# A change to a kernel

A Trainium2 kernel in raw Bass. Each change is traced through the code before it is run; then its result is given, and at the end why.

## The inputs

From the reference program:

~~~python
D_MODEL = 1024
BATCH = 1
SEQ = 256
DEPTH = 2
GRID_W = 64
N_MIXERS = 2
NA_HEADS = 16
NA_HEAD_DIM = D_MODEL // NA_HEADS
NA_KH = 8
NA_KW = 16
DA_HEADS = 8
DA_HEAD_DIM = D_MODEL // (2 * DA_HEADS)
Q_BLOCK = 128
T5_BUCKETS = 32
T5_MAX_DIST = 128
D_FF = 2816
CONV_WIDTH = 3
PLE_DIM = 256
N_NORMS = 5
N_A_LAYERS = (DEPTH + 1) // 2
N_B_LAYERS = DEPTH // 2
EPS = 1e-6
DEPTH_2 = 1
HG_HEADS = 4
HG_KDIM = 128
HG_VDIM = 128
HG_FDIM = HG_HEADS * HG_KDIM
HG_WIDTH = HG_HEADS * HG_VDIM
CHUNK = 64
MLA_HEADS = 4
Q_LORA = 256
KV_LORA = 128
NOPE_DIM = 128
ROPE_DIM = 64
V_DIM = 128
QK_DIM = NOPE_DIM + ROPE_DIM
MLA_WIDTH = MLA_HEADS * V_DIM
QBLOCK = 128
ROPE_THETA = 10000.0
MIX_WIDTH = HG_WIDTH + MLA_WIDTH
IN_SIZES = (HG_FDIM, HG_FDIM, HG_WIDTH, HG_WIDTH, Q_LORA, KV_LORA, ROPE_DIM)
IN_WIDTH = sum(IN_SIZES)
_drawn_inputs = setup_inputs
def setup_inputs(seed=0):
    out = dict(first_inputs(seed))
    for name, value in second_inputs(seed + 1).items():
        if name != "x":
            out[name + "_2"] = value
    return out
def setup_inputs(seed=0):
    import zlib
    import numpy as np
    out = dict(_drawn_inputs(seed))
    spreads = {}
    factors = {'ffn_conv_b': 3.507,
     'ln_ffn1_2': 8.0,
     'ln_mix_2': 6.291,
     'hg_out_norm_2': 26.36,
     'q_a_norm_2': 8.0,
     'kv_a_norm_2': 24.4,
     'ln_ffn2_2': 27.742,
     'ln_ple_2': 64.0,
     'ln_final_2': 8.238,
     'p_2': 3.441,
     'w_ple_gate_2': 5.162,
     'w_ple_proj_2': 3.444}
    for name, (base, spread) in spreads.items():
        noise = np.random.default_rng([zlib.crc32(name.encode()), seed]).standard_normal(out[name].shape)
        drawn = base * np.exp(spread * noise) if base else spread * noise
        out[name] = __import__('jax').numpy.asarray(drawn.astype(out[name].dtype))
    for name, factor in factors.items():
        out[name] = (out[name] * factor).astype(out[name].dtype)
    return out
~~~

## The kernel

This version passes the check below. Parts that the changes do not touch are left out, as marked.

~~~python
from contextlib import ExitStack
import math
import numpy as np
import concourse.bass as bass
from concourse import mybir
ALU = mybir.AluOpType
ACT = mybir.ActivationFunctionType
F32 = mybir.dt.float32
F32R = mybir.dt.float32r
I32 = mybir.dt.int32
AX = mybir.AxisListType
P = 128
S = 256
T = S // P
D = 1024
KT = D // P
# ... lines 17 to 39 left out
LEVELS = [64, 32, 16, 8, 4]
QUAD, CROSS = 5, 6
# ... lines 42 to 55 left out
def plan(w):
# ... lines 57 to 64 left out
    cols = [0, 0]
# ... lines 66 to 111 left out
    for ph, kind in enumerate(PHASES):
# ... lines 113 to 119 left out
        if kind in ("na", "da"):
# ... lines 121 to 124 left out
            for name in BANK_ORDER[ph].split():
                if name == "n1":
                    norm_stage(ph, 1)
                elif name == "taps":
                    stage("taps", 1)
                elif name[0] == "o":
# ... lines 131 to 136 left out
                elif name[0] in "cTV":
# ... lines 138 to 151 left out
        elif kind in ("ffn", "glu"):
# ... lines 153 to 159 left out
            elif ph == 6:
# ... lines 161 to 173 left out
        elif kind == "ple":
# ... lines 175 to 180 left out
        else:
# ... lines 182 to 222 left out
            for i in range(1, QUAD + 1):
# ... lines 224 to 238 left out
def two_blocks(nc, w, out):
# ... lines 240 to 242 left out
    with ctx:
# ... lines 244 to 247 left out
        acc = ctx.enter_context(nc.psum_tensor("acc", [P, 4, BANK], F32))
# ... lines 249 to 263 left out
        ident = sb("ident", [P, P])
# ... lines 265 to 310 left out
        qk = [z(2048, 3072) if i in (0, 1, 3, QUAD) else z(8192, 9216) for i in range(CROSS + 1)]
# ... lines 312 to 341 left out
        xn_ready, x_ready = sem("xn_ready"), sem("x_ready")
# ... lines 343 to 390 left out
        seen = (slice(0, S), slice(S, S + P))
# ... lines 392 to 405 left out
        def bank(g, a=None):
# ... lines 407 to 420 left out
        def output_half(ph, q, t, j):
            src = bank(G[f"o{ph}.{q}"] + t)[:, j * 256:j * 256 + 256].rearrange("p (a b) -> p a b", a=2)
            k = 2 * j if q == 0 else 4 + 2 * j
            return backwards(src), slice(k, k + 2), slice(t * P, (t + 1) * P)
# ... lines 425 to 432 left out
        rows = [(w["norm_g"][l, i], KT) for l in range(2) for i in (0, 2, 4)]
        rows += [(w[k][0], KT) for k in ("ln_ffn1_2", "ln_mix_2", "ln_ffn2_2", "ln_ple_2")]
        rows += [(w["q_a_norm_2"][0], 2), (w["kv_a_norm_2"][0], 1), (w["da_subln_g"][0], 1)]
        starts = [sum(n for _, n in rows[:i]) for i in range(len(rows))]
        def early_rows(eng):
            for (src, n), at in zip(rows[1:7], starts[1:7]):
                eng.dma_start(vrow[at:at + n, :], src.rearrange("(r p) -> r p", p=P)).then_inc(rows_loaded, 16)
        def late_rows(eng):
            for (src, n), at in zip(rows[7:], starts[7:]):
# ... lines 442 to 459 left out
        def _(sp):
# ... lines 461 to 489 left out
            for i, (t, q) in enumerate(((0, 0), (0, 1), (1, 1))):
                half = slice(q * 512, (q + 1) * 512)
# ... lines 492 to 495 left out
        def _(pool):
# ... lines 497 to 531 left out
            link(pool.memset(ident[:, :], 0.0))
            select(ident[:, :], 1.0, [(0, [[-1, P]], 1, ALU.not_equal)], ident_ready)
# ... lines 534 to 579 left out
            for ph in range(1, 10):
                powers(f"pre{ph}.1")
# ... lines 582 to 587 left out
                if ph == 7:
                    powers("ckv1")
                    def fall(i):
                        m = LEVELS[i]
# ... lines 592 to 602 left out
                    for i, m in list(enumerate(LEVELS))[1:]:
# ... lines 604 to 608 left out
                    select(lmask[:, QUAD, :].rearrange("p (b r) -> p b r", r=4), 0,
# ... lines 610 to 615 left out
                    for i in range(2, len(LEVELS)):
# ... lines 617 to 620 left out
                    pool.wait_ge(qk_ready, QUAD - 1)
                    pool.tensor_tensor(dec[QUAD % 2].rearrange("p (b r) -> p b r", r=4), bv, over(quad_ends, 4), ALU.subtract)\
# ... lines 623 to 634 left out
        def _(act):
# ... lines 636 to 645 left out
            def feed_half(i):
                n = fed[0]
                size = slabs[n][1] * slabs[n][2] // 2
                half = slice(i * size, (i + 1) * size)
# ... lines 650 to 660 left out
            def tile_parts(ph, t, steps=range(8)):
                if ph < 10:
                    for i in steps:
                        if i >= 2:
                            act.wait_ge(part_ready, H[f"n{ph}.{t}"] - 8 + i - 1)
                        elif (ph, t) in ACC_TURN:
                            act.wait_ge(turn_full, 2 * ACC_TURN.index((ph, t)) + i + 1)
                        else:
                            full(act, G[f"n{ph}.{t}"] + i)
                        k = split_order(ph)[i]
                        split(hT_hi[:, k, t * P:(t + 1) * P], turned_block(ph, t, i), gains_of(ph, k))
            def pre(ph, t, qs=None):
                quarters = ph and PHASES[ph - 1] == "ple" and t == 1
                for q in range(3 if quarters else 2) if qs is None else qs:
                    if q == 1 and quarters:
                        act.wait_ge(x_quarter, ple_index(ph - 1) + 1)
                    elif ph:
                        act.wait_ge(x_ready, 4 * (ph - 1) + 2 * t + min(q, 1) + 1)
                    elif q == 0:
                        act.wait_ge(x_loaded[t], 16)
                    cs = slice(256 + q * 256, 512 + q * 256) if q and quarters else slice(q * 512, (q + 1) * 512)
                    square_sum((pp if ph == 10 else xn)[:, t, cs], x[:, t, cs], E[f"pre{ph}.{t}"][1] + q, 1.0 / 32)
            def post(ph, t, qs=range(2)):
                for q in qs:
                    if ph in ACC:
                        act.wait_ge(acc_full, ACC[ph] + 2 * t + q + 1)
                    else:
                        act.wait_ge(down_done, B[f"down{ph}"] + FT - 1 + 2 * t + q)
                    scale = 1.0 / 32
                    if ph in UNSCALED:
                        i, c = E[f"pre{ph}.{t}"]
                        act.wait_ge(rstd_done, i + 1)
                        scale = rstd[:, c:c + 1]
                    square_sum(junk[:, 2 * t + q, :], acc[:, 2 * t + q, :], E[f"post{ph}.{t}"][1] + q, scale)
            def gates(ph, n):
                i, c = E[f"pre{ph}.{n // 2 if n < 4 else 1}"]
                act.wait_ge(rstd_done, i + 1)
                act.wait_ge(acc_full, ACC[ph] + n + 1)
                dst, src = gate_piece(n)
                act.activation(dst, src, ACT.Sigmoid, scale=rstd[:, c:c + 1]).then_inc(sig_done, 1)
            def attention_end(ph):
                b = B[f"wo{ph}"]
                feed(b + 5)
                post(ph, 0)
                table(ACT.Gelu_apprx_tanh)
                feed(b + 6)
                pre(ph + 1, 0)
                post(ph, 1, (0,))
                tile_parts(ph + 1, 0, range(4))
                post(ph, 1, (1,))
                tile_parts(ph + 1, 0, range(4, 8))
                pre(ph + 1, 1, (0,))
                tile_parts(ph + 1, 1, range(4))
                pre(ph + 1, 1, (1,))
                tile_parts(ph + 1, 1, range(4, 8))
            def table(func):
                act.activation(spare[:, :], ident[:, 0:1], func)
            def scales_out(ph):
                act.wait_ge(scales_full, UNSCALED.index(ph) + 1)
                act.activation(rb7 if ph == 7 else rb, acc[:, 0, 0:S], ACT.Copy).then_inc(scales_ready, 1)
            def gated_end(ph):
                if ph + 1 in UNSCALED:
                    gated_end_unscaled(ph)
                    return
                b = B[ph] + 1
                if ph == 2:
                    gates(2, 1)
                    feed(b + 6)
                    pre(3, 0)
                    gates(2, 2)
                    gates(2, 3)
                    tile_parts(3, 0, range(2))
                    pre(3, 1, (0,))
                    tile_parts(3, 0, range(2, 4))
                    pre(3, 1, (1,))
                    gates(2, 4)
                    tile_parts(3, 0, range(4, 6))
                    pre(3, 1, (2,))
                    tile_parts(3, 0, range(6, 8))
                    feed(b + 7)
                    tile_parts(3, 1)
                    return
                gates(ph, 1)
                pre(ph + 1, 0)
                feed(b + 6)
                gates(ph, 2)
                gates(ph, 3)
                tile_parts(ph + 1, 0, range(2))
                pre(ph + 1, 1, (0,))
                tile_parts(ph + 1, 0, range(2, 4))
                gates(ph, 4)
                tile_parts(ph + 1, 0, range(4, 6))
                pre(ph + 1, 1, (1, 2))
                tile_parts(ph + 1, 0, range(6, 8))
                feed(b + 7 if ph < 9 else 0)
                tile_parts(ph + 1, 1)
            def gated_end_unscaled(ph):
                b = B[ph] + 1
                gates(ph, 1)
                feed(b + 6)
                gates(ph, 2)
                tile_parts(ph + 1, 0, range(6))
                gates(ph, 3)
                tile_parts(ph + 1, 0, range(6, 8))
                pre(ph + 1, 0)
                gates(ph, 4)
                pre(ph + 1, 1)
                tile_parts(ph + 1, 1)
                feed(b + 7)
                table(ACT.Silu)
            def mixer_end():
                b = B["wo7"]
                feed(b + 7)
                tile_parts(8, 0)
                pre(8, 0)
                pre(8, 1)
                tile_parts(8, 1)
            def evac(g, dst, src, func=ACT.Copy):
                full(act, g)
                act.activation(dst, src, func).then_inc(bank_free[g % WORK], 1)
            def exps(ph, u, n, slot, maps, sc=sc):
                act.wait_ge(max_done, units_before[ph] + u + 1)
                for i in range(2 * maps):
                    if ph == 0:
                        tile = sc0[:, slot + i // 2, (i % 2) * P:(i % 2) * P + P]
                    else:
                        tile = sc[:, slot + i // 2, (i % 2) * S:(i % 2) * S + S]
                    act.activation(tile, tile, ACT.Exp, bias=stat[:, u % 4, i:i + 1],
                                   accum_out=rsum[:, u % 4, i:i + 1]).then_inc(exp_done, 1)
            def unit_exps(ph, u):
                exps(ph, u, UNITS, 2 * (u % 2), 2)
            def weights_turned(ph, u):
                if u >= 2:
                    full(act, G[f"V{ph}.{u - 2}"])
                g = G[f"T{ph}.{u}"]
                evac(g, pts[:, u % 2, :], bank(g))
            def head_squares(ph, u):
                head_sums(ph, u)
                head_out(ph, u)
            def head_sums(ph, u):
# ... lines 801 to 969 left out
            def ffn(ph, kind):
                b, c0, d0 = B[ph], B[f"tiles{ph}"], B[f"down{ph}"]
                feed(b + 3)
                for c in range(FT):
# ... lines 974 to 981 left out
                    elif c < FT - 1:
# ... lines 983 to 990 left out
                    elif c == FT - 1:
# ... lines 992 to 998 left out
                    elif c == FT - 1:
# ... lines 1000 to 1004 left out
                if ple_next(ph):
# ... lines 1006 to 1015 left out
                    for t in range(T):
                        pre(ph + 1, t)
# ... lines 1018 to 1020 left out
                else:
                    tile_parts(ph + 1, 0)
                    for t in range(T):
                        pre(ph + 1, t)
            def gains(src, n):
                act.dma_start(gb[:, 0:n], bass.AP(src.tensor, src.offset, [[0, P], [1, n]])).then_inc(gb_loaded, 16)
            def mixer(b):
# ... lines 1028 to 1048 left out
                def decay(i):
                    m = LEVELS[i]
# ... lines 1051 to 1118 left out
                act.wait_ge(dec_in, QUAD + 1)
                full(act, G["lev3"] + 1)
                act.activation(qk[QUAD], dec[QUAD % 2], ACT.Exp, scale=-1.0)
                act.activation(dec[QUAD % 2], dec[QUAD % 2], ACT.Exp).then_inc(dec_done, 1)
# ... lines 1123 to 1140 left out
            act.dma_start(vrow[0:KT, :], rows[0][0].rearrange("(r p) -> r p", p=P)).then_inc(first_row, 16)
# ... lines 1142 to 1144 left out
            pre(0, 0)
            high_half(0)
            pre(0, 1, (0,))
            evacuated(act, G["vec"])
            tile_parts(0, 0, range(4))
            pre(0, 1, (1,))
# ... lines 1151 to 1170 left out
            for ph, kind in enumerate(PHASES):
# ... lines 1172 to 1181 left out
                elif kind in ("ffn", "glu"):
                    ffn(ph, kind)
                elif kind == "mix":
# ... lines 1185 to 1195 left out
        def _(dve):
# ... lines 1197 to 1218 left out
            def slices(n):
                return slice(0, n), slice(n, 2 * n)
# ... lines 1221 to 1228 left out
            def tile_parts(ph, t, steps=range(8)):
                if ph < 10:
                    for i in steps:
                        k, tile = split_order(ph)[i], slice(t * P, (t + 1) * P)
                        split(hT_lo[:, k, tile], turned_block(ph, t, i), hT_hi[:, k, tile],
                              H[f"n{ph}.{t}"] - 8 + i + 1, gains_of(ph, k))
            def normed(ph, t):
                if f"n{ph}.{t}" in X:
                    i, c = E[f"pre{ph}.{t}"]
                    dve.wait_ge(rstd_done, i + 1)
                    for q in range(2):
                        half = slice(q * 512, (q + 1) * 512)
                        dve.tensor_scalar(xn[:, t, half], x[:, t, half], rstd[:, c:c + 1], None, ALU.mult)\
                            .then_inc(xn_ready, 1)
            def post_scaled(ph, t, qs=range(2)):
# ... lines 1244 to 1247 left out
                for q in qs:
                    dve.wait_ge(sq_done, EV[i][2] - 1 + q)
                    half = slice(q * 512, (q + 1) * 512)
                    if ph in UNSCALED:
                        r = E[f"pre{ph}.{t}"][1]
# ... lines 1253 to 1259 left out
            def post_added(ph, t):
# ... lines 1261 to 1264 left out
                for q in range(2):
                    half = slice(q * 512, (q + 1) * 512)
# ... lines 1267 to 1270 left out
                post_added(ph, t)
            def add_gated(ph, n):
                t, c = (n // 2, slice((n % 2) * 512, (n % 2) * 512 + 512)) if n < 3 else (1, slice(256 * n - 256, 256 * n))
                dve.wait_ge(sig_done, 5 * ple_index(ph) + n + 1)
                link(dve.tensor_tensor(xn[:, t, c], xn[:, t, c], pp[:, t, c], ALU.mult))
                dve.tensor_tensor(x[:, t, c], x[:, t, c], xn[:, t, c], ALU.add)\
                    .then_inc(x_quarter if n == 3 else x_ready, 1)
            def add(t, q):
                dve.wait_ge(acc_full, ACC[7] + 2 * t + q + 1)
                xv = x[:, t, q * 512:(q + 1) * 512]
                dve.tensor_tensor(xv, acc[:, 2 * t + q, :], xv, ALU.add).then_inc(x_ready, 1)
            def attention_end(ph):
                b = B[f"wo{ph}"]
                feed(b + 5)
                post(ph, 0)
                if ph == 3:
                    feed_half(0)
                post_scaled(ph, 1, (0,))
                tile_parts(ph + 1, 0, range(4))
                post_scaled(ph, 1, (1,))
                tile_parts(ph + 1, 0, range(4, 6))
                post_added(ph, 1)
                tile_parts(ph + 1, 0, range(6, 8))
                tile_parts(ph + 1, 1)
                if ph == 3:
                    feed_half(1)
            def first_rows_out():
                i, c = E["pre10.0"]
                dve.wait_ge(rstd_done, i + 1)
                dve.wait_ge(gb_loaded, 16 * 6)
                for q in range(2):
                    half = slice(q * 512, (q + 1) * 512)
                    dve.scalar_tensor_tensor(out=xn[:, 0, half], in0=x[:, 0, half], scalar=rstd[:, c:c + 1],
                                             in1=gb[:, half], op0=ALU.mult, op1=ALU.mult).then_inc(out_ready, 1)
            def scaled_columns(c0, c1):
                if c0 == 512:
                    dve.wait_ge(x_quarter, 3)
                else:
                    dve.wait_ge(x_ready, 4 * 9 + 3 + (c0 > 512))
                dve.tensor_tensor(xn[:, 1, c0:c1], x[:, 1, c0:c1], gb[:, c0:c1], ALU.mult).then_inc(out_scaled, 1)
            def gated_end_unscaled(ph):
                b = B[ph] + 1
                feed(b + 5)
                add_gated(ph, 0)
                add_gated(ph, 1)
                feed(b + 6)
                tile_parts(ph + 1, 0)
                add_gated(ph, 2)
                add_gated(ph, 3)
                add_gated(ph, 4)
                tile_parts(ph + 1, 1)
                feed(b + 7)
            def gated_end(ph):
                if ph + 1 in UNSCALED:
                    gated_end_unscaled(ph)
                    return
                b = B[ph] + 1
                if ph == 2:
                    feed(b + 5)
                    add_gated(2, 0)
                    add_gated(2, 1)
                    feed(b + 6)
                    normed(3, 0)
                    add_gated(2, 2)
                    add_gated(2, 3)
                    tile_parts(3, 0, range(4))
                    add_gated(2, 4)
                    tile_parts(3, 0, range(4, 8))
                    normed(3, 1)
                    tile_parts(3, 1)
                    return
                add_gated(ph, 0)
                add_gated(ph, 1)
                feed(b + 5)
                normed(ph + 1, 0)
                feed(b + 6)
                add_gated(ph, 2)
                if ph == 9:
                    first_rows_out()
                tile_parts(ph + 1, 0, range(2))
                add_gated(ph, 3)
                if ph == 9:
                    scaled_columns(0, 512)
                    scaled_columns(512, 768)
                tile_parts(ph + 1, 0, range(2, 4))
                add_gated(ph, 4)
                if ph == 9:
                    scaled_columns(768, D)
                tile_parts(ph + 1, 0, range(4, 8))
                normed(ph + 1, 1)
                tile_parts(ph + 1, 1)
            def mixer_end():
                b = B["wo7"]
                feed(b + 5)
                add(0, 0)
                feed(b + 6)
                add(0, 1)
                add(1, 0)
                tile_parts(8, 0, range(5))
                add(1, 1)
                tile_parts(8, 0, range(5, 8))
                feed(b + 7)
                tile_parts(8, 1)
            def expand(u):
                dve.wait_ge(rpb_loaded if u < 4 else late_rpb_loaded, 256)
                if u == 0:
                    dve.wait_ge(wmask_ready, 1)
                m = wmask[:, :]
                for j in range(2):
                    src = near_rows[:, 2 * (u % 4) + j, :, :]
                    ins = dve.tensor_tensor(near[:, u % 2, j, :].rearrange("p (a c r) -> p a c r", a=2, r=4),
                                            bass.AP(src.tensor, src.offset, [src.ap[0], [125, 2], [1, 32], [RPB_W, 4]]),
                                            bass.AP(m.tensor, m.offset, [m.ap[0], [32, 2], [1, 32], [0, 4]]), ALU.add)
                ins.then_inc(table_ready, 1)
            def scores(ph, u):
                u0, base, slot = units_before[ph], score_bank(u), 2 * (u % 2)
                dve.wait_ge(s_full, u0 + u + 1)
                if u >= 2:
                    full(dve, last(ph, "T", u - 2))
                if ph == 0:
                    dve.wait_ge(table_ready, u + 1)
                if ph == 0:
                    ins = dve.scalar_tensor_tensor(out=sc0[:, slot:slot + 2, :], in0=acc[:, base:base + 2, 0:S],
                                                   scalar=0.125, in1=near[:, u % 2, :, :], op0=ALU.mult, op1=ALU.add)
                else:
                    for j in range(2):
                        ins = dve.scalar_tensor_tensor(out=sc[:, slot + j, :].rearrange("p (a b) -> p a b", a=2),
                                                       in0=acc[:, base + j, :].rearrange("p (a b) -> p a b", a=2),
                                                       scalar=0.125, in1=window2(bias[:, u, :]), op0=ALU.mult, op1=ALU.add)
                ins.then_inc(s_free, 1)
# ... lines 1401 to 1555 left out
            def ffn(ph, kind):
# ... lines 1557 to 1562 left out
                for c in range(FT):
# ... lines 1564 to 1604 left out
                    if kind == "glu" and c == 2:
                        for t in range(T):
                            i, r = E[f"pre{ph}.{t}"]
# ... lines 1608 to 1627 left out
                elif ph == 6:
# ... lines 1629 to 1640 left out
            def mixer(b):
# ... lines 1642 to 1674 left out
                def keyed(i):
                    m = LEVELS[i]
# ... lines 1677 to 1682 left out
                def gather(i):
                    for q in range(2):
# ... lines 1685 to 1691 left out
                        if i == QUAD:
# ... lines 1693 to 1697 left out
                        n, r = P // (2 * LEVELS[i]), LEVELS[i]
                        m = lmask[:, i, r:P]
                        to = A[:, 4 * q:4 * q + 4, r:P]
                        dve.copy_predicated(bass.AP(to.tensor, to.offset, [to.ap[0], [P, 4], [2 * r, n], [1, r]]),
# ... lines 1702 to 1722 left out
                for i in range(3):
                    for t in range(T):
                        tile = slice(t * P, (t + 1) * P)
# ... lines 1726 to 1754 left out
                for t in range(T):
                    tile = slice(t * P, (t + 1) * P)
# ... lines 1757 to 1762 left out
                dve.wait_ge(dec_done, QUAD + 1)
                dve.tensor_tensor(qk[QUAD], qk[QUAD], hk.rearrange("p h t -> p (h t)"), ALU.mult)
                dve.tensor_tensor(dec[QUAD % 2], dec[QUAD % 2], hq.rearrange("p h t -> p (h t)"), ALU.mult).then_inc(qk_ready, 1)
# ... lines 1766 to 1770 left out
                gather(QUAD)
# ... lines 1772 to 1786 left out
                for t in range(T):
                    tile = slice(t * P, (t + 1) * P)
# ... lines 1789 to 1827 left out
            low_half(0)
            tile_parts(0, 0, range(4))
            low_half(1)
            tile_parts(0, 0, range(4, 8))
            normed(0, 1)
            low_half(2)
            low_half(3)
            tile_parts(0, 1)
            fed[0] = FIRST
            feed(3)
            lambdas()
            rotary()
            feed(4)
            def taps_out():
                dve.wait_ge(lam_exp, 1)
                link(dve.tensor_tensor(lamc[:, 2:3], lame[:, 1:2], lame[:, 0:1], ALU.subtract))
                dve.tensor_scalar(lamc[:, 3:4], lamc[:, 2:3], LAMBDA_INIT, None, ALU.subtract)
                g = G["taps"]
                full(dve, g)
                dve.tensor_copy(convT[:, :, :], bank(g)[:, 0:2 * N_CONV].rearrange("p (l c) -> p l c", l=2))
                dve.tensor_copy(vecT[:, N_EARLY:N_VEC], bank(g)[:, 2 * N_CONV:2 * N_CONV + N_VEC - N_EARLY])
                dve.tensor_copy(vecT[:, KT:N_EARLY], bank(g)[:, 2 * N_CONV + N_VEC - N_EARLY + KT:2 * N_CONV + N_VEC])\
                    .then_inc(bank_free[g % WORK], 1)
                evacuated(dve, g)
                dve.tensor_scalar(subg[:, :], vecT[:, G_SUBLN:G_SUBLN + 1], 1.0 - LAMBDA_INIT, None, ALU.mult)
            for ph, kind in enumerate(PHASES):
                b = B[ph]
                if kind in ("na", "da"):
                    if kind == "na":
                        attention0()
                    else:
                        dve.wait_ge(bias_dma, 16 * DA_HEADS)
                        attention3()
                    attention_end(ph)
                elif kind in ("ffn", "glu"):
                    ffn(ph, kind)
                elif kind == "mix":
                    mixer(b)
                    mixer_end()
                else:
                    gated_end(ph)
            i, c = E["pre10.1"]
            dve.wait_ge(rstd_done, i + 1)
            dve.wait_ge(out_scaled, 3)
            dve.tensor_scalar(xn[:, 1, 512:D], xn[:, 1, 512:D], rstd[:, c:c + 1], None, ALU.mult).then_inc(out_ready, 1)
        @block.tensor
        def _(pe):
            def product3(dst, stationary, moving, first, last):
                pe.matmul(dst, stationary[0], moving[0], start=first, stop=False)
                pe.matmul(dst, stationary[0], moving[1], start=False, stop=False)
                return pe.matmul(dst, stationary[1], moving[0], start=False, stop=last)
            def slab(n):
                pe.wait_ge(lo_done, n + 1)
                k, c = slabs[n][1:3]
                return [r[:, n % RING, 0:k * c].rearrange("p (k n) -> p k n", k=k) for r in (w_hi, w_lo)]
            def both(pair, *at):
                return [v[at] for v in pair]
            hT, aux = (hT_hi, hT_lo), (aux_hi, aux_lo)
            every = slice(None)
            def cols(i, n=P):
                return slice(i * n, (i + 1) * n)
            def turn(g, blocks):
                b = open_bank(pe, g)
                for i, v in enumerate(blocks):
                    rows, width = v.shape
                    ins = pe.transpose(b[0:width, i * P:i * P + rows], v, ident[0:rows, 0:rows])
                ins.then_inc(bank_full[g % WORK], 1)
            def columns(g, n):
                v, b = slab(n), open_bank(pe, g)
                for c in range(2):
                    for k in range(KT):
                        ins = product3(b[:, cols(c, S)], both(v, every, k, cols(c)), both(hT, every, k, every),
                                       k == 0, k == KT - 1)
                ins.then_inc(bank_full[g % WORK], 1)
            def turn_x(ph, t):
                if ph == 10:
                    return
                if PHASES[ph] == "ple":
                    b = [open_bank(pe, G[f"n{ph}.{t}"] + i) for i in range(2)]
                    for k in range(KT):
                        if k % 4 == 0:
                            pe.wait_ge(x_ready, 4 * (ph - 1) + 2 * t + k // 4 + 1)
                        ins = pe.transpose(b[k % 2][:, cols(k // 2)], x[:, t, cols(k)], ident[:, :])
                        if k >= KT - 2:
                            ins.then_inc(bank_full[(G[f"n{ph}.{t}"] + k % 2) % WORK], 1)
                    return
                for q in range(2):
                    if ph in UNSCALED:
                        whole = PHASES[ph - 1] == "ple" and t == 1
                        if whole:
                            pe.wait_ge(x_quarter, ple_index(ph - 1) + 1)
                        pe.wait_ge(x_ready, 4 * (ph - 1) + 2 * t + (2 if whole else q + 1))
                        src = x
                    else:
                        pe.wait_ge(xn_ready, X[f"n{ph}.{t}"] - 1 + q)
                        src = xn
                    b = acc[:, 2 * t + q, :]
                    for i in range(4):
                        ins = pe.transpose(b[:, cols(i)], src[:, t, cols(4 * q + i)], ident[:, :])
                    ins.then_inc(turn_full, 1)
            def turn_scales(ph):
                for t in range(T):
                    i, c = E[f"pre{ph}.{t}"]
                    pe.wait_ge(rstd_done, i + 1)
                    ins = pe.transpose(acc[:, 0, cols(t)], over(rstd[:, c], P), ident[:, :])
                ins.then_inc(scales_full, 1)
            def keep_busy(n):
                for _ in range(n):
                    pe.matmul(work[:, WORK - 1, 0:P], ident[:, :], ident[:, :], start=True, stop=True)
            def turn_taps():
                pe.wait_ge(taps_loaded, 16 * 4)
                g = G["taps"]
                d = open_bank(pe, g)
                for l in range(2):
                    pe.transpose(d[:, l * N_CONV:(l + 1) * N_CONV], crow[0:N_CONV, l, :],
                                 ident[0:N_CONV, 0:N_CONV])
                n = N_VEC - N_EARLY
                pe.wait_ge(late_rows_loaded, 16 * 6)
                pe.transpose(d[:, 2 * N_CONV:2 * N_CONV + n], wrow[0:n, :], ident[0:n, 0:n])
                pe.wait_ge(rows_loaded, 16 * 6)
                ins = pe.transpose(d[:, 2 * N_CONV + n:2 * N_CONV + N_VEC], vrow[0:N_EARLY, :],
                                   ident[0:N_EARLY, 0:N_EARLY])
                ins.then_inc(bank_full[g % WORK], 1)
            def rows(g, n, width):
                for kh in range(2):
                    v = slab(n + kh)
                    for t in range(T):
                        b = open_bank(pe, g + t) if kh == 0 else work[:, (g + t) % WORK, :]
                        for k in range(4):
                            ins = product3(b[:, 0:width], both(hT, every, 4 * kh + k, cols(t)), both(v, every, k, every),
                                           kh == 0 and k == 0, kh == 1 and k == 3)
                        if kh == 1:
                            ins.then_inc(bank_full[(g + t) % WORK], 1)
                        elif t == 1:
                            ins.then_inc(used, 1)
            def value_rows(ph, half, kh, t, ks=range(4)):
                v, g = slab(B[ph] + VALUE_SLABS[ph][half] + kh), G[f"v{ph}.{half}.{t}"]
                b = open_bank(pe, g) if kh == 0 else work[:, g % WORK, :]
                for k in ks:
                    if ph == 3 and half == 0:
                        split_done(pe, ph, t, 4 * kh + k)
                    ins = product3(b, both(hT, every, 4 * kh + k, cols(t)), both(v, every, k, every),
                                   kh == 0 and k == 0, kh == 1 and k == 3)
                if ks[-1] < 3:
                    return
                if kh == 1:
                    ins.then_inc(bank_full[g % WORK], 1)
                elif t == 1:
                    ins.then_inc(used, 1)
            def acc_piece(n, t, half, kh, first, last):
                v = slab(n)
                for k in range(4):
                    ins = product3(acc[:, 2 * t + half, :], both(hT, every, 4 * kh + k, cols(t)),
                                   both(v, every, k, every), first and k == 0, last and k == 3)
                return ins
            def gate_pieces(ph, n):
                for t in range(T):
                    for i in range(4 if t == 0 else 2):
                        half, kh = i // 2, i % 2
                        v = slab(n + i)
                        for k in range(4):
# ... lines 1989 to 1994 left out
                        elif t == 1:
# ... lines 1996 to 2000 left out
                for j in range(2):
# ... lines 2002 to 2005 left out
                    for kh in range(2):
# ... lines 2007 to 2014 left out
                        elif j == 1:
# ... lines 2016 to 2023 left out
            def first_rows(t, kh):
# ... lines 2025 to 2046 left out
                elif t == 1:
                    ins.then_inc(used, 1)
            def unit_scores(ph, u):
# ... lines 2050 to 2053 left out
                for a in range(2):
                    for j in range(2):
                        p = slice(j * 64, j * 64 + 64)
# ... lines 2057 to 2062 left out
                if ph == 0:
                    for a, p0 in ((0, 96), (1, 0)):
                        for j in range(2):
                            p = slice(j * 64, j * 64 + 64)
# ... lines 2067 to 2077 left out
            def unit_values(ph, u):
# ... lines 2079 to 2081 left out
                if ph == 0:
                    for t in range(T):
                        evacuated(pe, G[f"v0.{u // 4}.{t}"])
                    for rows, n0, n1 in ((vtok[:, 1, :], 0, 96), (vmid, 96, 160), (vtok[:, 0, :], 160, S)):
                        for j in range(2):
                            c0 = (2 * u + j) * NA_DIM
                            ins = pe.matmul(b[j * NA_DIM:(j + 1) * NA_DIM, n0:n1], rows[:, c0:c0 + NA_DIM],
# ... lines 2089 to 2099 left out
            def output_piece(ph, kh, t, half, ks=range(4)):
# ... lines 2101 to 2104 left out
                for k in ks:
                    if half == 0 and ph == 0:
                        pe.wait_ge(part_ready, H[f"V0.{4 * kh + k}"])
                    elif half == 0 and k % 2 == 0:
# ... lines 2109 to 2115 left out
                elif t == 1:
# ... lines 2117 to 2319 left out
            def mixer(b):
                def tile_rows(g, n, width, t, kh):
                    v = slab(n + kh)
                    d = open_bank(pe, g) if kh == 0 else work[:, g % WORK, :]
                    for k in range(4):
                        split_done(pe, 7, t, 4 * kh + k)
                        ins = product3(d[:, 0:width], both(hT, every, 4 * kh + k, cols(t)), both(v, every, k, every),
                                       kh == 0 and k == 0, kh == 1 and k == 3)
                    if kh == 1:
                        ins.then_inc(bank_full[g % WORK], 1)
                    elif t == 1:
                        ins.then_inc(used, 1)
                def first_latents(part):
                    v = [slab(b + kh) for kh in range(2)]
                    d = open_bank(pe, G["c0"]) if part == 0 else work[:, G["c0"] % WORK, :]
                    for n, k in enumerate(BLOCKS[4 * part:4 * part + 4]):
                        split_done(pe, 7, 0, k)
                        ins = product3(d[:, 0:QLORA + KVLORA + ROPE], both(hT, every, k, cols(0)),
                                       both(v[k // 4], every, k % 4, every), part == 0 and n == 0, part == 1 and n == 3)
                    if part == 1:
                        ins.then_inc(bank_full[G["c0"] % WORK], 1)
                def latents(t, kh):
                    tile_rows(G[f"c{t}"], b, QLORA + KVLORA + ROPE, t, kh)
                def forget(t, kh):
                    tile_rows(G[f"hf{t}"], b + 2, HGW, t, kh)
                def values(t, kh):
                    tile_rows(G["hi"] + t, b + 8, HGW, t, kh)
                def gate_piece(t, kh):
                    v = slab(b + 10 + kh)
                    if kh == 0:
                        pe.wait_ge(s_free, units_before[7] + t + 1)
                    for k in range(4):
                        ins = product3(acc[:, t, :], both(hT, every, 4 * kh + k, cols(t)), both(v, every, k, every),
                                       kh == 0 and k == 0, kh == 1 and k == 3)
                    if kh == 1:
                        ins.then_inc(gate_full, 1)
                    elif t == 1:
                        ins.then_inc(used, 1)
                def scores(pair):
                    heads = (2 * pair, 2 * pair + 1)
                    for a in range(2):
                        n = S - a * P
                        for u in heads:
                            p = slice(64 * (u % 2), 64 * (u % 2) + 64)
                            pe.matmul(acc[:, u, seen[a]], qr[p, pair, cols(1 - a)], kr[p, 0:n], start=True, stop=False)
                        for u in heads:
                            ins = pe.matmul(acc[:, u, seen[a]], qn[:, u, cols(1 - a)], kn[:, u, 0:n],
                                            start=False, stop=True)
                            if a == 1:
                                ins.then_inc(s_full, 1)
                def weights(u):
                    pe.wait_ge(exp_done, exps_before(7) + 2 * (u + 1))
                    turn(G[f"T7.{u}"], [sc7[:, u, cols(i)] for i in range(3)])
                def outputs(u):
                    evacuated(pe, G[f"T7.{u}"])
                    g = G[f"V7.{u}"]
                    d = open_bank(pe, g)
                    for a, k in ((0, 0), (0, 1), (1, 0)):
                        ins = pe.matmul(d[:, cols(a)], pts7[:, u % 2, cols(2 * a + k)], vm[:, k, cols(u)],
                                        start=k == 0, stop=k == 1 - a)
                    ins.then_inc(bank_full[g % WORK], 1)
                def level(i):
                    q, k = [v.rearrange("p (h t) -> p h t", h=4) for v in (dec[i % 2] if i == QUAD else qk[i], qk[i])]
                    ks, qs = (slice(0, 64), slice(64, P)) if i == 0 else (slice(0, P), slice(0, P))
                    pe.wait_ge(qk_ready, i + 1)
                    for j in range(2):
                        g = G[f"lev{i}"] + j
                        d = open_bank(pe, g)
                        for h in range(2):
                            for t in range(T):
                                if 0 < i < QUAD:
                                    late = q[:, 2 * j + h, cols(t)].rearrange("p (b e r) -> p b e r", e=2, r=LEVELS[i])
                                    ins = pe.matmul(d[:, cols(2 * h + t, 64)].rearrange("p (b r) -> p b r", r=LEVELS[i]),
                                                    k[:, 2 * j + h, cols(t)], late[:, :, 1, :], start=True, stop=True)
                                else:
                                    ins = pe.matmul(d[ks, cols(2 * h + t)][:, qs], k[:, 2 * j + h, cols(t)][:, ks],
                                                    q[:, 2 * j + h, cols(t)][:, qs], start=True, stop=True)
                        ins.then_inc(bank_full[g % WORK], 1)
                n = B["wo7"]
                def late_piece(t, half, ks=range(4)):
                    if t == 0 and half == 0:
                        pe.wait_ge(part_ready, H["omla"])
                        pe.wait_ge(gate_read, T)
                        pe.wait_ge(s_free, units_before[7] + MLA_HEADS)
                    v = slab(n + half)
                    for k in ks:
                        ins = product3(acc[:, 2 * t + half, :], both(aux, every, k, cols(t)), both(v, every, k, every),
                                       k == 0, False)
                    if t == 1 and ks[-1] == 3:
                        ins.then_inc(used, 1)
                first_latents(0)
                turn_x(7, 1)
                first_latents(1)
                forget(0, 0)
                forget(0, 1)
                latents(1, 0)
                latents(1, 1)
                forget(1, 0)
                forget(1, 1)
                for t in range(T):
                    evacuated(pe, G[f"c{t}"])
                    turn(G["m"] + t, [cn[:, t, cols(i)] for i in range(3)])
                turn_scales(7)
                columns(G["hq0"], b + 4)
                pe.wait_ge(part_ready, H["m"])
                v = slab(b + 5)
                for t in range(T):
                    for i, (c0, c1) in enumerate(((0, 512), (512, 768))):
                        g = G["q"] + 2 * t + i
                        d = open_bank(pe, g)
                        for k in range(2):
                            ins = product3(d[:, 0:c1 - c0], both(aux, every, k, cols(t)), both(v, every, k, slice(c0, c1)),
                                           k == 0, k == 1)
                        ins.then_inc(bank_full[g % WORK], 1)
                v = slab(b + 6)
                for i in range(2):
                    g = G["kn"] + i
                    d = open_bank(pe, g)
                    for h in range(2):
                        ins = product3(d[:, cols(h, S)], both(v, every, 0, slice((2 * i + h) * 256, (2 * i + h) * 256 + 128)),
                                       both(aux, every, 2, every), True, True)
                    ins.then_inc(bank_full[g % WORK], 1)
                vv = [u[:, 0, :].rearrange("p (h c) -> p h c", h=MLA_HEADS)[:, :, NOPE:NOPE + VD] for u in v]
                for t in range(T):
                    g = G["vm"] + t
                    d = open_bank(pe, g).rearrange("p (h c) -> p h c", h=MLA_HEADS)
                    product3(d, both(aux, every, 2, cols(t)), vv, True, True).then_inc(bank_full[g % WORK], 1)
                columns(G["hq1"], b + 7)
                for i in range(4):
                    evacuated(pe, G["q"] + i)
                for t in range(T):
                    turn(G["qt"] + t, [qtok[:, t, h * QK:h * QK + NOPE] for h in range(MLA_HEADS)])
                pe.wait_ge(rope_done, 1)
# ... lines 2453 to 2499 left out
                level(QUAD)
# ... lines 2501 to 2507 left out
                for i in range(2):
                    evacuated(pe, G["hi"] + i)
                    evacuated(pe, G[f"lev{QUAD}"] + i)
# ... lines 2511 to 2538 left out
            for ph, kind in enumerate(PHASES):
# ... lines 2540 to 2544 left out
                elif kind in ("ffn", "glu"):
                    ffn(ph)
                elif kind == "mix":
# ... lines 2548 to 2570 left out
~~~

## The check

Each version is built for the chip and then run in the instruction-level simulator with its race detector on. The run must end, and the outputs must be finite and agree with the reference within bounds. A version can fail by a data race, a semaphore race, a deadlock, NaN or inf, wrong values, a read of memory that it has not written, or a refusal by the build. The simulator fills memory that was never written with NaN and refuses most reads of bytes that still belong to an earlier tile.

## Change 1, to the kernel above

~~~diff
--- before.py
+++ after.py
@@ -1886,11 +1886,19 @@
             every = slice(None)
             def cols(i, n=P):
                 return slice(i * n, (i + 1) * n)
+            def flip(d, v):
+                for r in range(0, P, 64):
+                    some = slice(r, r + 64)
+                    ins = pe.transpose(d[:, some], v[some, :], ident[some, some])
+                return ins
             def turn(g, blocks):
                 b = open_bank(pe, g)
                 for i, v in enumerate(blocks):
                     rows, width = v.shape
-                    ins = pe.transpose(b[0:width, i * P:i * P + rows], v, ident[0:rows, 0:rows])
+                    if rows == P:
+                        ins = flip(b[0:width, cols(i)], v)
+                    else:
+                        ins = pe.transpose(b[0:width, i * P:i * P + rows], v, ident[0:rows, 0:rows])
                 ins.then_inc(bank_full[g % WORK], 1)
             def columns(g, n):
                 v, b = slab(n), open_bank(pe, g)
@@ -1907,7 +1915,7 @@
                     for k in range(KT):
                         if k % 4 == 0:
                             pe.wait_ge(x_ready, 4 * (ph - 1) + 2 * t + k // 4 + 1)
-                        ins = pe.transpose(b[k % 2][:, cols(k // 2)], x[:, t, cols(k)], ident[:, :])
+                        ins = flip(b[k % 2][:, cols(k // 2)], x[:, t, cols(k)])
                         if k >= KT - 2:
                             ins.then_inc(bank_full[(G[f"n{ph}.{t}"] + k % 2) % WORK], 1)
                     return
@@ -1923,7 +1931,7 @@
                         src = xn
                     b = acc[:, 2 * t + q, :]
                     for i in range(4):
-                        ins = pe.transpose(b[:, cols(i)], src[:, t, cols(4 * q + i)], ident[:, :])
+                        ins = flip(b[:, cols(i)], src[:, t, cols(4 * q + i)])
                     ins.then_inc(turn_full, 1)
             def turn_scales(ph):
                 for t in range(T):
~~~

### Trace

1. Hunks in order.
 - Hunk 1a adds `flip(d, v)`: two `pe.transpose` calls, `r` = 0 and 64. They read `v[some, :]` and `ident[some, some]`, write `d[:, some]`, and the second instruction is returned.
 - Hunk 1b, in `turn`: blocks with `rows == P` go through `flip(b[0:width, cols(i)], v)`; other blocks keep the old line. Bank `g % WORK` of `work`, semaphore `bank_full[g % WORK]`.
 - Hunk 2, in the `ple` branch of `turn_x`: 8 blocks of `x[:, t, cols(k)]` into two work banks `b[k % 2]`.
 - Hunk 3, in the other branch of `turn_x`: 4 blocks per half into `acc[:, 2 * t + q, :]`, semaphore `turn_full`.
 - No buffer, pool or semaphore is added. `turn_scales` and `turn_taps` keep their whole transposes.

2. Values of `flip`. With `r = 0`, `v[0:64, :]` is 64 rows by `width`, the identity operand is `ident[0:64, 0:64]`, and the output is `d[:, 0:64]`, `width` partitions by 64 columns. With `r = 64`, the operands are `v[64:128, :]`, `ident[64:128, 64:128]` and `d[:, 64:128]`. Is the second identity block really an identity? `ident` is zeroed, then `select(ident[:, :], 1.0, [(0, [[-1, P]], 1, ALU.not_equal)], ident_ready)` puts ones on the diagonal, so rows 64 to 127 crossed with columns 64 to 127 hold ones where p equals c. Column c of `d` gets row c of `v` for all 128 columns. The arithmetic is the old transpose, exactly.

3. Shapes and names. `cols(i)` in `turn` is `slice(i * P, i * P + P)`, equal to the old `i * P:i * P + rows` when `rows` is 128. `cols` is defined just above `flip`, and `ident` at block level. Slicing a sliced view again already occurs in `level` as `d[ks, cols(2 * h + t)][:, qs]`. Both inputs start at the same partition, 0 or 64, and the Trainium skill's TensorE page allows row positions at 0, 32, 64 and 96. The output starts at partition 0. Each operand is legal by itself.

4. Does any wait lose an increment? In `turn`, `ins` is the last transpose of the last block, and one `ins.then_inc(bank_full[g % WORK], 1)` follows the loop, as before. In the `ple` branch the increments come at `k = 6` and `k = 7`, one per bank, on the second half of that block. In the `acc` branch there is one `turn_full` increment per `q`, after four blocks, hence eight transposes. All counts are unchanged, and the TensorE page has matmuls ending in program order, so the later half carries the signal properly. No deadlock and no semaphore race comes from these hunks.

5. Do the two halves disturb each other's written bits? The PSUM page says that a starting matmul clears bits over its whole bank and quadrants without clearing data, and that transposes packed into one bank are fine because nothing accumulates. The halves write disjoint columns, 0 to 63 and 64 to 127, and neither adds to old data. Even if the second half clears the first half's bits, the first half's values stay. No wrong value follows in this sequential reading.

6. Where do the two halves sit in the array? The contraction dimension of a transpose is the row count of `v`. Before, it was 128 rows for each block that `flip` now takes, so each of these transposes occupied all row groups and consecutive ones could not run on separate row tiles. Now the half at `r = 0` has 64 contraction rows at partitions 0 to 63, row groups 0 and 1; the half at `r = 64` has partitions 64 to 127, row groups 2 and 3. These are two different row tiles. The TensorE page says such matmuls run concurrently, a few nanoseconds apart.

7. Do those two row tiles write one PSUM bank? Take hunk 3 with `t = 0, q = 0, i = 0`: `b = acc[:, 0, :]`. The first half writes `acc[0:128, 0, 0:64]`, the second `acc[0:128, 0, 64:128]`. `acc` is `[P, 4, BANK]`, each index of the second dimension serving as one bank, and the two columns ranges lie in the same one. With width 128 both touch all four quadrants. The Trainium skill's PSUM page states that different row tiles may not access the same bank at the same time, that the ISA cannot forbid it, and that software must synchronize them; measured, such a pair raises a collision, even though the columns are disjoint in a bank × quadrant.

8. Does anything order the pair? Inside `flip` there are only the two `pe.transpose` calls: no wait, no increment on the first half, and no other instruction between. Issue order on TensorE is the only relation. Matmuls starting and ending in program order does not stop two of them overlapping in between, and that overlap is precisely what row tiling offers. So nothing separates the writes.

9. A middle trip and the last. At `i = 1`, the first half writes columns 128 to 191 from row tile 0 directly after the previous half wrote columns 64 to 127 from row tile 64: another adjacent pair in the same bank. At `i = 3` the halves write columns 384 to 447 and 448 to 511, again adjacent. With four blocks there are seven neighbouring pairs across row tiles per bank, all unordered.

10. Does alternating banks in hunk 2 help? `b[k % 2]` changes only between blocks. For `k = 0` both halves write `b[0][:, 0:64]` and `b[0][:, 64:128]` back to back. At `k = 7` both write `b[1]`, columns 384 to 447 and 448 to 511. The conflict stays inside each `flip`.

11. `turn`: `turn(G["m"] + t, [cn[:, t, cols(i)] for i in range(3)])` has 128-row blocks, assuming `cn` has 128 partitions like its use suggests, and each goes to one bank with the same pair. `turn(G[f"T7.{u}"], ...)` likewise. Smaller `width` narrows the quadrants but both halves still share them.

12. Does the rest of the printed kernel use row tiles in a way that makes this harmless? In the mixer's `scores`, `p = slice(64 * (u % 2), 64 * (u % 2) + 64)` also makes two row tiles, but the output is `acc[:, u, seen[a]]`, a different bank for each `u`; the following `qn` product contracts over 128 rows. In `unit_values`, `b[j * NA_DIM:(j + 1) * NA_DIM, n0:n1]` splits output partitions, which are column tiles in different quadrants. Those cases keep row tiles apart by bank, which `flip` does not.

13. Weighing. The values, shapes, counts and identity blocks all close. What remains is two unordered TensorE writes from row tiles 0 and 64 into one bank and the same quadrants, present in every `flip` on every schedule, starting at the first whole-block transpose. The page also warns that the result can be an error or silently wrong data; the race detector should name the unordered pair first. The remaining doubt is whether the detector treats same-engine row tiles as concurrent. The forecast is a PSUM bank conflict between the two halves of a transpose.

Verdict before the run: it fails with a data race (chance of passing: 13 in 100).

### Result

The version failed with a data race.

~~~text
PsumBankConflict: PSUM bank conflict (core 0): PE WRITE(acc) and the earlier PE WRITE(acc) both use PSUM bank 0, partitions 0-31, and nothing orders them: the earlier instruction is PE instruction #17 and engine PE is only synchronized with PE instructions through #11. PSUM collision: two Tensor Engine matmuls from different row tiles (stationary operands at SBUF partitions 0 and 64, tiling mode 64x128) write the same PSUM bank quadrant (partitions 0-127 and 0-127) without ordering. The PE array runs different row tiles of one tiling mode concurrently; on trn2 this is NRT error 1004 (PSUM_COLLISION) at 4 or more fp32 columns per matmul and silently wrong sums at 1-2 columns.
Prior Instruction I-5707 :  PE Matmult wait:S[xn_ready]>=1 out=[dt.float32@acc_set:[[2048, 128], [1, 64]]] in=[dt.float32@ident_set:[[128, 64], [1, 64]], dt.float32@xn_set:[[2048, 64], [1, 128]]] start_tensor_calc=True stop_tensor_calc=True is_transpose=True tile_size=(64, 128) tile_position=(0, 0) 
Current Instruction I-5708 :  PE Matmult out=[dt.float32@acc_set+64:[[2048, 128], [1, 64]]] in=[dt.float32@ident_set+8256:[[128, 64], [1, 64]], dt.float32@xn_set+131072:[[2048, 64], [1, 128]]] start_tensor_calc=True stop_tensor_calc=True is_transpose=True tile_size=(64, 128) tile_position=(64, 0) 
~~~

## Trying a fix

Steps 6 to 9 of the trace found this fault: I-5707 and I-5708 are the `r = 0` and `r = 64` halves of the first printed `acc` flip, at tile positions (0, 0) and (64, 0), both in bank 0. Splitting `v` by width instead keeps all 128 rows in each half, for every caller of `flip`.

~~~diff
--- before.py
+++ after.py
@@ -1888,7 +1888,8 @@
                 return slice(i * n, (i + 1) * n)
             def flip(d, v):
-                for r in range(0, P, 64):
-                    some = slice(r, r + 64)
-                    ins = pe.transpose(d[:, some], v[some, :], ident[some, some])
+                width = v.shape[1]
+                for c in range(0, width, 64):
+                    some = slice(c, min(c + 64, width))
+                    ins = pe.transpose(d[some, :], v[:, some], ident[:, :])
                 return ins
             def turn(g, blocks):
~~~

Each half now contracts over partitions 0 to 127, so no two row tiles meet. The outputs lie in partitions 0 to 63 and 64 to 127, which are separate quadrants of one bank, as in `unit_values`. Every element is still written once, a width below 128 is clamped, and the last half still carries the signal. The remaining risk is a build rule against a transpose at column position 64, or an unprinted block shape; both look unlikely. Chance of passing: 87 in 100.

The patched version was refused by the build.

~~~text
DOES NOT COMPILE: (Matmult: I-5708)Source Kernel "kernel:"File "kernel.py",line 1893 [INTERNAL_ERROR] [NCC_IBIR151] PSUM partition on transpose matrix multiplication outputs must be 0, got partition 64 instead!
[cut]
~~~

### A second try, on top of the first

The first try's cause holds, but its patch fell short: it gave the build an output that it refuses. NCC_IBIR151 names I-5708, a transpose whose PSUM output starts at partition 64, where 0 is required. With `some = slice(64, 128)`, `d[some, :]` starts there, so a split by width cannot stand. The row split keeps every output at partition 0 but needs order between row tiles 0 and 64, inside a flip and from one flip to the next. A semaphore raised by the first half and awaited before the second supplies the former. Swapping the halves in every other flip supplies the latter: neighbouring halves of two flips share a row tile, and each wait covers all earlier PE instructions. The second half stays free for its caller's signal.

~~~diff
--- before.py
+++ after.py
@@ -341,4 +341,5 @@
         sq_done, rstd_done = sem("sq_done"), sem("rstd_done")
         xn_ready, x_ready = sem("xn_ready"), sem("x_ready")
+        half_flipped = sem("half_flipped")
         part_hi, part_ready = sem("part_hi"), sem("part_ready")
         s_full, s_free, max_done = sem("s_full"), sem("s_free"), sem("max_done")
@@ -1887,9 +1888,15 @@
             def cols(i, n=P):
                 return slice(i * n, (i + 1) * n)
+            flips = [0]
             def flip(d, v):
-                width = v.shape[1]
-                for c in range(0, width, 64):
-                    some = slice(c, min(c + 64, width))
-                    ins = pe.transpose(d[some, :], v[:, some], ident[:, :])
+                order = (0, 64) if flips[0] % 2 == 0 else (64, 0)
+                flips[0] += 1
+                for i, r in enumerate(order):
+                    some = slice(r, r + 64)
+                    if i == 1:
+                        pe.wait_ge(half_flipped, flips[0])
+                    ins = pe.transpose(d[:, some], v[some, :], ident[some, some])
+                    if i == 0:
+                        ins.then_inc(half_flipped, 1)
                 return ins
             def turn(g, blocks):
~~~

Flip n raises `half_flipped` to n and then waits for n, so the count closes with no deadlock. Halves on different row tiles always have a wait between them, while touching halves of neighbouring flips share a tile. Outputs start at partition 0 and the values are the old ones. The risks are one more semaphore against an unprinted total, and row-tiled products in left-out lines meeting a flip in one bank. Chance of passing: 82 in 100.

The patched version passed the check.

The run confirms that one wait in each flip and the alternating order leave no refused pair in the simulator; the patched version was not run on a chip. This cures the fault and keeps the 64-row halves, giving up the overlap of two halves within a flip. Neither risk named in the forecast, the semaphore total or the left-out row-tiled products, showed. The first try's guess that a build rule against its transposes looked "unlikely" proved wrong.

## Why change 1 failed

The deciding rule comes from the message and from the Trainium skill's PSUM page: different row tiles of one tiling mode run concurrently and may not write one bank × quadrant unsynchronized, and queue order does not settle it. Before the change each 128-row block was one transpose spanning all the rows, so these blocks held no pair of row tiles.

The first try met a second rule, from the build: a float32 transpose, as all of these are, must write its PSUM output from partition 0. Column tiles at partition 64, which `unit_values` uses for ordinary products, are therefore closed to these float32 transposes.

A chip would be harmed too by the failing version: the PSUM page measures error 1004 for such writes at 4 or more fp32 columns, and these write 64. No chip run of this kernel is shown.

The trace in hindsight. The forecast was right. Steps 6 to 8 decided it: two row tiles, one bank, no wait. The arithmetic of step 9 holds: eight transposes give seven adjacent cross-tile pairs.

Step 7's "even though the columns are disjoint" goes beyond the PSUM page, which states disjoint columns for two different engines and gives no column layout for row tiles; the message now shows columns 0–63 against 64–127 refused.

Step 12's "Those cases keep row tiles apart by bank" is false for `unit_values`, where `j * NA_DIM` separates column tiles by output partitions. The first try leaned on that same case, but it uses plain matmuls and says nothing of what a transpose may do.

Step 10's "The conflict stays inside each `flip`" is too narrow: the second half of `k = 0` and the first half of `k = 2` also write `b[0]` from different row tiles, with no wait on PE's own work between them. In the patched version the wait in the flip of `k = 1` orders that pair.

Step 11 guesses the row count of `cn`, whose allocation is left out. The result settles step 13's doubt: the detector does treat same-engine row tiles as concurrent. The patched version shows that a split along the rows can stand once its halves are ordered.

To carry over. When a TensorE matmul or transpose is split along its contraction rows, check whether the pieces start at different SBUF partitions and write the same PSUM bank and quadrants. Disjoint columns and program order do not make such unsynchronized row tiles safe. Give each row tile its own bank, or order the pieces with a semaphore, also from one split to a later one that writes the same bank and quadrants from another row tile. A float32 transpose cannot instead be split into pieces whose PSUM outputs start above partition 0, since the build refuses them.
